# A change to a kernel

A Trainium2 kernel in Tile. Each change is traced through the code before it is run; then its result is given, and at the end why.

## The inputs

From the reference program:

~~~python
D_MODEL = 2048
BATCH = 1
SEQ = 256
DEPTH = 2
CHUNK = 64
Q_BLOCK = 128
HEAD_DIM = 128
N_HEADS = D_MODEL // HEAD_DIM
SB_HEADS = N_HEADS // 2
DIFF_HEADS = N_HEADS - SB_HEADS
SB_DIM = HEAD_DIM
DIFF_QK_DIM = HEAD_DIM // 2
DIFF_V_DIM = HEAD_DIM
ROT_DIM = DIFF_QK_DIM // 4
ROPE_THETA = 500000.0
SB_WIDTH = SB_HEADS * SB_DIM
DIFF_QK_WIDTH = DIFF_HEADS * 2 * DIFF_QK_DIM
DIFF_V_WIDTH = DIFF_HEADS * DIFF_V_DIM
MIX_WIDTH = SB_WIDTH + DIFF_V_WIDTH
IN_WIDTH = 3 * SB_WIDTH + 2 * DIFF_QK_WIDTH + DIFF_V_WIDTH
D_FF = (-(-8 * D_MODEL // 3) + 255) // 256 * 256
EPS = 1e-6
kernel_name = "stickbreak_diffattn_hybrid_encoder"
_drawn_inputs = setup_inputs
def setup_inputs(seed: int = 0) -> dict:
    key = jax.random.key(seed)
    ks = jax.random.split(key, 16)
    f32 = jnp.float32
    def nrm(k, shape, fan_in):
        return jax.random.normal(k, shape, f32) * (fan_in ** -0.5)
    def gain(k, shape):
        return 1.0 + 0.02 * jax.random.normal(k, shape, f32)
    return {
        "x": jax.random.normal(ks[0], (BATCH, SEQ, D_MODEL), f32),
        "w_in": nrm(ks[1], (DEPTH, D_MODEL, IN_WIDTH), D_MODEL),
        "w_o": nrm(ks[2], (DEPTH, MIX_WIDTH, D_MODEL), MIX_WIDTH),
        "sb_out_norm": gain(ks[3], (DEPTH, SB_HEADS, SB_DIM)),
        "diff_subln": gain(ks[4], (DEPTH, DIFF_HEADS, DIFF_V_DIM)),
        "lambda_q1": 0.1 * jax.random.normal(ks[5], (DEPTH, DIFF_QK_DIM), f32),
        "lambda_k1": 0.1 * jax.random.normal(ks[6], (DEPTH, DIFF_QK_DIM), f32),
        "lambda_q2": 0.1 * jax.random.normal(ks[7], (DEPTH, DIFF_QK_DIM), f32),
        "lambda_k2": 0.1 * jax.random.normal(ks[8], (DEPTH, DIFF_QK_DIM), f32),
        "pre_mix_norm": gain(ks[9], (DEPTH, D_MODEL)),
        "post_mix_norm": gain(ks[10], (DEPTH, D_MODEL)),
        "pre_ffn_norm": gain(ks[11], (DEPTH, D_MODEL)),
        "post_ffn_norm": gain(ks[12], (DEPTH, D_MODEL)),
        "w_gate": nrm(ks[13], (DEPTH, D_MODEL, D_FF), D_MODEL),
        "w_up": nrm(ks[14], (DEPTH, D_MODEL, D_FF), D_MODEL),
        "w_down": nrm(ks[15], (DEPTH, D_FF, D_MODEL), D_FF),
    }
def setup_inputs(seed=0):
    import zlib
    import numpy as np
    out = dict(_drawn_inputs(seed))
    spreads = {}
    factors = {'sb_out_norm': 3.381, 'diff_subln': 4.005, 'post_ffn_norm': 3.664}
    for name, (base, spread) in spreads.items():
        noise = np.random.default_rng([zlib.crc32(name.encode()), seed]).standard_normal(out[name].shape)
        drawn = base * np.exp(spread * noise) if base else spread * noise
        out[name] = __import__('jax').numpy.asarray(drawn.astype(out[name].dtype))
    for name, factor in factors.items():
        out[name] = (out[name] * factor).astype(out[name].dtype)
    return out
~~~

## The kernel

This version passes the check below. Parts that the changes do not touch are left out, as marked.

~~~python
import math
from contextlib import ExitStack, nullcontext
import concourse.bass as bass
import concourse.tile as tile
from concourse import mybir
from concourse._compat import with_exitstack
from concourse.masks import make_identity
F32 = mybir.dt.float32
F32R = mybir.dt.float32r
BF16 = mybir.dt.bfloat16
AF = mybir.ActivationFunctionType
ALU = mybir.AluOpType
AX = mybir.AxisListType
PSUM = bass.MemoryType.PSUM
P = 128
D = 2048
S = 256
L = 2
NT = S // P
# ... lines 20 to 22 left out
CW = 512
EPS = 1e-6
NEG = -1e30
# ... lines 26 to 57 left out
def lambda_init(layer):
    return 0.8 - 0.6 * math.exp(-0.3 * layer)
# ... lines 60 to 63 left out
def gate_order(c):
    if c in MORE_AT or c == MORE_AT[0] - 1:
        return MORE_ORDER
    return FIRST_ORDER if c == 0 else tuple(range(KT // 2))
def in_order(n):
    if n == 0:
        return tuple(range(KT // 2))
    return IN_LAST if n == len(PAIRS) - 1 else IN_ORDER
def weight_order():
    order = []
    def queue_pair(name, l, kp, c):
        order.append((name, l, kp, c))
# ... lines 76 to 78 left out
    for l in range(L):
        lay = {"in": {}, "o": {}, "gate": {}, "up": {}, "down": {}}
        for n, (ca, cb) in enumerate(PAIRS):
            for kp in in_order(n):
                lay["in"][ca, kp] = queue_pair("w_in", l, kp, ca)
                lay["in"][cb, kp] = queue_pair("w_in", l, kp, cb)
                if kp in IN_NOW[n]:
                    plain.add(lay["in"][cb, kp])
# ... lines 87 to 90 left out
        for c, kp in order_o:
            lay["o"][c, kp] = queue_pair("w_o", l, kp, c)
            if c == 3 and kp in O_SEVEN:
                own.add(lay["o"][c, kp])
            if c == 1 and kp in KP_O[:2]:
                plain.add(lay["o"][c, kp])
        aside[lay["o"][1, KP_O[1]]] = "sums"
        for c in range(FF // CW):
            for kp in gate_order(c):
                lay["gate"][c, kp] = queue_pair("w_gate", l, kp, c)
                lay["up"][c, kp] = queue_pair("w_up", l, kp, c)
                if kp in gate_sevens(c):
                    sevens.add(lay["up"][c, kp])
        for half in range(2):
# ... lines 105 to 108 left out
            for c, kp in order_d:
                lay["down"][c, kp] = queue_pair("w_down", l, kp, c)
                if c % 2 and kp in DOWN_SEVEN[half]:
                    sevens.add(lay["down"][c, kp])
        plan.append(lay)
    return order, plan, sevens, plain, own, aside
def weights_laid_out(inputs):
# ... lines 116 to 118 left out
    for o, (name, l, kp, c) in zip(out, order):
# ... lines 120 to 122 left out
class Rooms:
# ... lines 124 to 126 left out
    def __init__(self, tc, name):
# ... lines 128 to 130 left out
        self.sums = self.more("sums")
# ... lines 132 to 134 left out
    def end_of_sums(self):
        self.sums.release()
        self.sums = None
        self.late = self.more("late")
    def tile(self, *args, **kw):
        for tags, pool in ((self.PASSING, self.passing), (self.SUMS, self.sums), (self.LATE, self.late)):
            if kw["tag"] in tags:
                return pool.tile(*args, **kw)
        return self.lasting.tile(*args, **kw)
# ... lines 144 to 162 left out
):
    nc = tc.nc
    const = ctx.enter_context(tc.tile_pool(name="const", bufs=1))
    small = ctx.enter_context(tc.tile_pool(name="small", bufs=4))
# ... lines 167 to 170 left out
    def bank(name):
        return ps.tile([P, CW], F32, tag="b", bufs=3, name=name)
    def last_bank(name):
        return ps.tile([P, CW], F32, tag="o", bufs=1, name=name)
    def four_banks(odd, names):
        makers = (bank, bank, bank, last_bank) if odd else (acc_bank,) * 4
        return [make(n) for make, n in zip(makers, names)]
# ... lines 178 to 188 left out
    def fetch(upto):
        while len(raws) < min(upto, len(stream)):
            i = len(raws)
            for j in range(i, min(i + EARLY + 1, mix_raw[3])):
                if j in sevens and j not in sums:
                    summed(j)
            if i in sevens:
                raws.append(sums[i])
                continue
            if i + 1 in sevens:
                g = mix_raw[0].tile([P, 2, CW], F32, tag="G", bufs=mix_raw[1], name=f"G{i}")
                with not_ahead(i):
                    loads.append(nc.sync.dma_start(g, stream[i]))
                raws.append(g)
# ... lines 203 to 210 left out
            with not_ahead(i) if mixing else nullcontext():
                loads.append(nc.sync.dma_start(raw, stream[i]))
            raws.append(raw)
            if not mixing:
                usual.append((i, loads[-1]))
# ... lines 216 to 218 left out
    sums = {}
    def summed(i):
        sums[i] = mix_raw[0].tile([P, 2, CW], F32, tag="T", bufs=mix_raw[2], name=f"T{i}")
        with not_ahead(i):
            loads.append(nc.sync.dma_start(sums[i], stream[i]))
        nc.gpsimd.dma_start(sums[i][:, 0, :], stream[i - 1][:, 0, :], accum_op=ALU.add)
# ... lines 225 to 227 left out
    def mixed_weights(i):
# ... lines 229 to 254 left out
        if i in plain or i in own:
            with after_rests():
                nc.vector.tensor_tensor(out=u[:, 0, :], in0=g[:, 0, :], in1=u[:, 0, :], op=ALU.add)
# ... lines 258 to 260 left out
        t2 = u[:, 1, :]
        nc.vector.tensor_tensor(out=t2, in0=t2, in1=u[:, 0, :], op=ALU.subtract)
        nc.vector.tensor_tensor(out=g, in0=g, in1=t2.unsqueeze(1).to_broadcast([P, 2, CW]), op=ALU.add)
        split(th2, tl2, t2)
        split(th[:, 0:2, :], tl[:, 0:2, :], g)
        t2 = th2, tl2
        return {"b22": b22, "t1": t1, "t2": t2, "t3": t3, "t4": t4}
    def feed(upto):
        fetch(upto)
        while fed[0] < min(upto, len(stream)):
# ... lines 271 to 290 left out
            rests.append(rest)
    def rounded_next():
# ... lines 293 to 300 left out
        def rest(eng=nc.vector):
            r = eng.tensor_tensor(out=lo, in0=raw, in1=hi.bitcast(F32), op=ALU.subtract)
            if eng is nc.vector:
                rests.append(r)
# ... lines 305 to 329 left out
    kept = ctx.enter_context(tc.tile_pool(name="kept", bufs=1, space=bass.MemoryType.DRAM))
# ... lines 331 to 334 left out
    def load_x(t, h, src=None):
        cols = slice(h * D // 2, (h + 1) * D // 2)
        nc.sync.dma_start(xs[t][h], xv[t][:, cols] if src is None else src[:, t, cols])
    def put_away(nm, n):
        if n == 0:
            away.append(kept.tile([P, NT, D], F32, name=f"away_{nm}"))
# ... lines 341 to 349 left out
    def new_x_pool(nm):
        if x_pool[0] is not None:
# ... lines 352 to 357 left out
    spare = bank("spare")
# ... lines 359 to 361 left out
    ident = const.tile([P, P], F32, name="ident")
    make_identity(nc, ident)
# ... lines 364 to 368 left out
    lamsign = const.tile([P, L, 4], F32, name="lamsign")
    def late_constants(pool):
        negones = pool.tile([P, P], F32, tag="t2", name="negones")
        nc.gpsimd.dma_start(gains[:, 32:96], gain_columns[:, 32:96])
        nc.sync.dma_start(rope_sb, rope.rearrange("(t p) c -> p t c", p=P))
        nc.gpsimd.memset(negones, -1.0)
        nc.vector.tensor_copy(negone, negones)
        nc.gpsimd.affine_select(
            out=negones, in_=negones, compare_op=ALU.is_ge, fill=0.0, base=0, pattern=[[-1, P]], channel_multiplier=1
        )
        nc.vector.tensor_copy(negtri, negones)
        nc.vector.tensor_copy(ident16, ident)
        nc.gpsimd.memset(hidden, NEG)
        nc.gpsimd.affine_select(
            out=hidden, in_=hidden, compare_op=ALU.is_ge, fill=0.0, base=0, pattern=[[-1, P]], channel_multiplier=1
        )
        nc.gpsimd.memset(lamsign, 1.0)
    def lambdas():
        room = early_room([P, 2 * CW], "lams")
        lams = room[:, 0 : 4 * L * 64].rearrange("p (i c) -> p i c", i=4)
        lprod = room[:, 4 * L * 64 : 6 * L * 64].rearrange("p (i c) -> p i c", i=2)
        lsum = room[:, 6 * L * 64 : 6 * L * 64 + 2 * L].rearrange("p (i l) -> p i l", i=2)
        with in_turn():
            for i, v in enumerate((lambda_q1, lambda_k1, lambda_q2, lambda_k2)):
                nc.sync.dma_start(lams[:, i, :], v.rearrange("l d -> (l d)").partition_broadcast(P))
        yield 16
        for i in range(2):
            with after_rests():
                nc.vector.tensor_tensor(out=lprod[:, i, :], in0=lams[:, 2 * i, :], in1=lams[:, 2 * i + 1, :], op=ALU.mult)
            nc.vector.tensor_reduce(
                out=lsum[:, i, :], in_=lprod[:, i, :].rearrange("p (l d) -> p l d", l=L), axis=AX.X, op=ALU.add
            )
        nc.scalar.activation(lsum, lsum, AF.Exp)
        for l in range(L):
            c0 = 80 + l * NH
            with after_rests():
                nc.vector.tensor_scalar_mul(gains[:, c0 : c0 + NH], gains[:, c0 : c0 + NH], 1.0 - lambda_init(l))
            for q in range(2):
                col = lamsign[:, l, 2 * q + 1 : 2 * q + 2]
                nc.vector.tensor_tensor(out=col, in0=lsum[:, 1, l : l + 1], in1=lsum[:, 0, l : l + 1], op=ALU.subtract)
                nc.vector.tensor_scalar_add(col, col, -lambda_init(l))
        yield
    const.tile([P, LEVEL], F32, name="level")
    eps = const.tile([P, 1], F32, name="eps")
    nc.gpsimd.memset(eps, EPS)
    def rsqrt(dst, src, inv, nm):
        n = dst.shape[-1]
        m = small.tile([P, 2, 4], F32, tag="rsq", bufs=4, name=f"rsq_{nm}")
        u, ms = m[:, 0, 0:n], m[:, 1, 0:n]
        nc.scalar.activation(u, src, AF.Ln, scale=inv, bias=eps)
        nc.scalar.activation(dst, u, AF.Exp, scale=-0.5)
        nc.vector.tensor_scalar(out=ms, in0=src, scalar1=-0.5 * inv, scalar2=-0.5 * EPS, op0=ALU.mult, op1=ALU.add)
        if n == 1:
            newton(dst, u, ms)
            return
        nc.vector.tensor_tensor(out=u, in0=dst, in1=dst, op=ALU.mult)
        nc.vector.tensor_tensor(out=u, in0=u, in1=ms, op=ALU.mult)
        nc.vector.scalar_tensor_tensor(out=dst, in0=u, scalar=1.5, in1=dst, op0=ALU.add, op1=ALU.mult)
    def newton(y, u, ms):
        nc.vector.scalar_tensor_tensor(out=u, in0=y, scalar=ms, in1=y, op0=ALU.mult, op1=ALU.mult)
        nc.vector.scalar_tensor_tensor(out=y, in0=u, scalar=1.5, in1=y, op0=ALU.add, op1=ALU.mult)
    def turned_x(t, cg):
        pb = acc_bank(f"xT_ps{t}_{cg}")
        for j in range(4):
            nc.tensor.transpose(pb[:, j * P : (j + 1) * P], x_part(t, (cg * 4 + j) * P, P), ident)
        return pb
    def rounded_x(pb, t, cg, g0, tiles):
        for j in range(4):
            k = cg * 4 + j
            rounded = nc.scalar.activation(
                tiles[k][:, 0, t * P : (t + 1) * P], pb[:, j * P : (j + 1) * P], AF.Copy, scale=gains[:, g0 + k : g0 + k + 1]
            )
        return rounded
    def rest_of_x(pb, t, cg, g0, tiles, js=range(4)):
        for j in js:
            k = cg * 4 + j
            rest = nc.vector.scalar_tensor_tensor(
# ... lines 446 to 449 left out
                op0=ALU.mult,
# ... lines 451 to 453 left out
    def transposed(t, g0, tiles, cols=range(4)):
# ... lines 455 to 460 left out
    def squares_of(t, pool, nm, part, hs, behind=None):
        for h in hs:
            junk = pool.tile([P, CW], F32, tag="t2", name=f"junk_{nm}_{t}_{h}")
            with tc.issue_after(behind.ins) if behind else nullcontext():
                nc.scalar.activation(junk, x_part(t, h * CW, CW), AF.Square, accum_out=part[:, h : h + 1])
    def part_sums(t, nm):
        return small.tile([P, 4], F32, tag="ssp", name=f"ssp_{nm}_{t}")
    def inv_rms(t, pool, nm, parts=None, part=None):
        ss = small.tile([P, 1], F32, tag="ssx", name=f"ssx_{nm}_{t}")
        if part is None:
            part = part_sums(t, nm)
            if parts is None:
                squares_of(t, pool, nm, part, range(4))
        for h in range(4) if parts is not None else ():
            nc.scalar.activation(parts[h], parts[h], AF.Square, accum_out=part[:, h : h + 1])
        nc.vector.tensor_reduce(out=ss, in_=part, axis=AX.X, op=ALU.add)
        rs = small.tile([P, 3], F32, tag="rs", bufs=4, name=f"rs_{nm}_{t}")
# ... lines 478 to 483 left out
    def clear(n):
        return clock[0] >= burst[1] and (burst[0] is None or clock[0] + n <= burst[0])
    taken = []
    def banks_for(n, ticks, held=False):
        taken[:] = [until for until in taken if until > clock[0]]
        if len(taken) + n > 3 or not clear(ticks):
            return False
        taken.extend([math.inf if held else clock[0] + 2] * n)
        return True
    def give_back():
        taken[:] = [clock[0] + 1 if until == math.inf else until for until in taken]
    def start(gen, n=1):
        running.append([clock[0] + n, gen])
    def tick():
        clock[0] += 1
        for e in list(running):
            if e[0] <= clock[0]:
                try:
                    n = next(e[1])
                    e[0] = clock[0] + (PACE if n is None else n)
                except StopIteration:
                    running.remove(e)
    def run_until(done):
        while not done():
            tick()
    def unit(accs, stat, i, kp, toks, first, last, ahead=LOOKAHEAD):
        hi, lo = weights(i, ahead)
        for kk in range(2):
            tick()
            k = 2 * kp + kk
            for t in toks:
                st = stat[k]
                sh, sl = st[:, 0, t * P : (t + 1) * P], st[:, 1, t * P : (t + 1) * P]
# ... lines 517 to 520 left out
    def squared(pool, src, ssm, c, t, nm):
        junk = pool.tile([P, CW], F32, tag="t2", name=f"jm_{nm}_{t}_{c}")
        nc.scalar.activation(junk, src, AF.Square, accum_out=ssm[t][:, c : c + 1])
    def gained(src, mg, gpost, c, t):
        nc.vector.tensor_tensor(out=mg[t, c // 2][:, c % 2, :], in0=src, in1=gpost[:, c * CW : (c + 1) * CW], op=ALU.mult)
    def shared_added(acc, mg, c, t):
        m = mg[t, c // 2][:, c % 2, :]
        nc.vector.tensor_tensor(out=m, in0=acc, in1=m, op=ALU.add)
        return m
    def evac_sum(pool, acc, mg, ssm, gpost, c, t, nm, summed=False):
        src = acc if summed else shared_added(acc, mg, c, t)
        squared(pool, src, ssm, c, t, nm)
        gained(src, mg, gpost, c, t)
    def root_of(ssm, t, nm):
        tot = small.tile([P, 6], F32, tag="tot", name=f"tot_{nm}_{t}")
        three, most, half, ms, u, r = (tot[:, j : j + 1] for j in range(6))
        fourth = ssm[t][:, 3:4]
        nc.vector.tensor_reduce(out=three, in_=ssm[t][:, 0:3], axis=AX.X, op=ALU.add)
        nc.vector.tensor_scalar(out=most, in0=three, scalar1=1.0 / D, scalar2=EPS, op0=ALU.mult, op1=ALU.add)
        nc.vector.tensor_scalar(out=half, in0=three, scalar1=-0.5 / D, scalar2=-0.5 * EPS, op0=ALU.mult, op1=ALU.add)
        yield
        nc.scalar.activation(u, fourth, AF.Ln, scale=1.0 / D, bias=most)
        nc.scalar.activation(r, u, AF.Exp, scale=-0.5)
        nc.vector.tensor_scalar(out=ms, in0=fourth, scalar1=-0.5 / D, scalar2=half, op0=ALU.mult, op1=ALU.add)
        yield
        newton(r, u, ms)
        yield r
    def rescaled(mg, t, c, r):
        sl = x_part(t, c * CW, CW)
        nc.vector.scalar_tensor_tensor(out=sl, in0=mg[t, c // 2][:, c % 2, :], scalar=r, in1=sl, op0=ALU.mult, op1=ALU.add)
    def rescale(mg, ssm, t, nm, then=None, newest=None):
        halves = newest is not None
        *_, r = root_of(ssm, t, nm)
        if halves:
            xb = acc_bank(f"xb_{nm}")
            first = x_part(t, 0, CW)
            with tc.issue_after(newest[0].ins):
                nc.tensor.matmul(xb, ident, first, start=True, stop=False)
            turned = pool.tile([P, P], F32, tag="t2", name=f"r_{nm}")
            nc.scalar.activation(turned, ident, AF.Copy, scale=r)
            nc.tensor.matmul(xb, turned, mg[t, 0][:, 0, :], start=False, stop=True)
        for c in range(4):
            if halves and c == 0:
                continue
            if halves and c == 3:
                for a in (0, CW // 2):
                    sl = x_part(t, c * CW + a, CW // 2)
                    nc.vector.scalar_tensor_tensor(
                        out=sl, in0=mg[t, 1][:, 1, a : a + CW // 2], scalar=r, in1=sl, op0=ALU.mult, op1=ALU.add
# ... lines 570 to 573 left out
            if then is not None:
                then(t, c)
        if halves:
            nc.scalar.copy(first, xb)
            nc.scalar.dma_start(ov[t][:, 0:CW], first)
    def store(t, c):
        cols = slice(c * CW, (c + 1) * CW)
        nc.sync.dma_start(ov[t][:, cols], x_part(t, c * CW, CW))
    def norm_pair(pool, ob, mix, mixed, h0, gcol, nm):
        ss = small.tile([P, 4], F32, tag="oss", name=f"oss_{nm}")
        for i in range(4):
            junk = pool.tile([P, CW], F32, tag="t2", name=f"jo_{nm}_{i}")
            nc.scalar.activation(junk[:, 0:P], ob[:, i * P : (i + 1) * P], AF.Square, accum_out=ss[:, i : i + 1])
        yield
        rs = small.tile([P, 4], F32, tag="ors", name=f"ors_{nm}")
        rsqrt(rs, ss, 1.0 / P, nm)
        on = pool.tile([P, 4, P], F32, tag="t2", name=f"on_{nm}")
        nc.vector.tensor_tensor(
            out=on, in0=ob.rearrange("p (i d) -> p i d", i=4), in1=rs.unsqueeze(2).to_broadcast([P, 4, P]), op=ALU.mult
        )
        attending[0] -= 1
        yield
        yield
        while (nm[0] == "s" and pool.late is None) or not banks_for(1, 2):
            yield 1
# ... lines 599 to 602 left out
        pb = bank(f"oT_ps_{nm}")
        for i in range(4):
            nc.tensor.transpose(pb[:, i * P : (i + 1) * P], on[:, i, :], ident)
        for j in range(2):
# ... lines 607 to 609 left out
            nc.vector.scalar_tensor_tensor(
# ... lines 611 to 614 left out
                op0=ALU.mult,
                op1=ALU.subtract,
            )
            mixed.add(h0 + j)
    def attend(pool, kind, l, g, st, mix, mixed):
        for hp in range(2):
            while (hp, 1) not in st["w"] or "v" not in st or attending[0] or not clear(4):
                yield 1
            attending[0] += 1
            nm = f"{kind}{l}_{g}_{hp}"
            ob = ps.tile([P, CW], F32, tag="o", bufs=1, name=f"o_{nm}")
            v = st["v"]
            for j in range(2):
                cols = slice((2 * hp + j) * P, (2 * hp + j + 1) * P)
                w = st["w"][hp, j]
# ... lines 630 to 634 left out
            yield
            h0 = g * 4 + 2 * hp
            g0 = (64 if kind == "sb" else 80) + l * NH + h0
            yield from norm_pair(pool, ob, mix, mixed, h0 + (0 if kind == "sb" else NH), g0, nm)
    def stick_weights(pool, l, g, st):
        q, k = st["q"], st["k"]
        for hp in range(2):
            nm = f"sb{l}_{g}_{hp}"
            while math.inf in taken or not banks_for(2, 10, True):
                yield 1
            za, zb = bank(f"za_{nm}"), bank(f"zb_{nm}")
            za3 = za.rearrange("p (h q) -> p h q", h=2)
            zb3 = zb[:, 0:S].rearrange("p (h q) -> p h q", h=2)
            for j in range(2):
                h = 2 * hp + j
# ... lines 650 to 660 left out
            for z, a_ in parts:
                nc.scalar.activation(a_, z, AF.Abs)
            nc.scalar.activation(a, a, AF.Exp, scale=-1.0)
            yield
            nc.scalar.activation(a, a, AF.Ln, bias=1.0)
            for z, a_ in parts:
                nc.vector.scalar_tensor_tensor(out=a_, in0=z, scalar=0.0, in1=a_, op0=ALU.max, op1=ALU.add)
            yield
            ah = pool.tile([P, 2 * (S + P)], F32R, tag="ah", bufs=1, name=f"ah_{nm}")
            nc.scalar.activation(ah, a, AF.Copy)
            al = pool.tile([P, 2 * (S + P)], F32R, tag="al", bufs=1, name=f"al_{nm}")
            nc.vector.tensor_tensor(out=al, in0=a, in1=ah.bitcast(F32), op=ALU.subtract)
            yield
            yield
            for i, p in enumerate((ah, al)):
                pa, pb = p[:, 0 : 2 * S], p[:, 2 * S : 2 * S + S]
                nc.tensor.matmul(za, negtri, pa, start=False, stop=False, skip_group_check=True)
                nc.tensor.matmul(
                    za3[:, :, P:S], negone, pb.rearrange("p (h q) -> p h q", h=2), start=False, stop=i == 1, skip_group_check=True
                )
                nc.tensor.matmul(zb[:, 0:S], negtri, pb, start=False, stop=i == 1, skip_group_check=True)
            tag = "w_late" if (g, hp) == (1, 1) else "w"
            while tag == "w_late" and pool.late is None:
                yield 1
            w = pool.tile([P, 2 * (S + P) if tag == "w" else 4 * S], F32, tag=tag, bufs=3 if tag == "w" else 1, name=f"w_{nm}")
            nc.scalar.activation(w[:, 0 : 2 * S], za, AF.Exp)
            nc.scalar.activation(w[:, 2 * S : 2 * S + S], zb[:, 0:S], AF.Exp)
            yield
            give_back()
            yield
            for j in range(2):
                st["w"][hp, j] = (
                    w[:, j * S : j * S + P],
# ... lines 694 to 772 stand in the diff
        rb = pool.tile([P, NH, 16], F32, tag="rb", bufs=1, name=f"rb_{nm}")
        def table(a, b):
            return rope_sb[:, t, a:b].unsqueeze(1).to_broadcast([P, NH, b - a])
        eng = nc.gpsimd
        eng.tensor_tensor(out=ra, in0=v16, in1=table(0, 16), op=ALU.mult)
        eng.tensor_tensor(out=rb[:, :, 0:8], in0=v16[:, :, 8:16], in1=table(16, 24), op=ALU.mult)
        eng.tensor_tensor(out=rb[:, :, 8:16], in0=v16[:, :, 0:8], in1=table(24, 32), op=ALU.mult)
        eng.tensor_tensor(out=v16, in0=ra, in1=rb, op=ALU.add)
    def opening(pool, accs, xT, stats, sums_of, settle):
        xr = []
        def load():
            kp = len(xr)
            xr.append(pool.tile([P, 2, S], F32, tag="tok", name=f"xr{kp}"))
            nc.sync.dma_start(xr[kp], x_columns[:, 2 * kp : 2 * kp + 2, :])
        opened = []
        def split(k):
            g, src = gains[:, k : k + 1], xr[k // 2][:, k % 2, :]
            if k == 0:
                with tc.high_priority(offset=URGENT):
                    opened.append(nc.vector.tensor_scalar(out=xT[k][:, 0, :], in0=src, scalar1=g, scalar2=None, op0=ALU.mult))
            else:
                nc.scalar.activation(xT[k][:, 0, :], src, AF.Copy, scale=g)
            nc.vector.scalar_tensor_tensor(
                out=xT[k][:, 1, :], in0=src, scalar=g, in1=xT[k][:, 0, :].bitcast(F32), op0=ALU.mult, op1=ALU.subtract
            )
        xr.append(pool.tile([P, 2, S], F32, tag="tok", name="xr0"))
        nc.scalar.dma_start(gains[:, 0:32], gain_columns[:, 0:32])
        nc.scalar.dma_start(xr[0][:, 0, :], x_columns[:, 0, :])
        nc.scalar.dma_start(xr[0][:, 1, :], x_columns[:, 1, :])
        both = []
        for i in range(2):
            both.append((
                wpool.tile([P, 2, CW], F32, tag="raw", bufs=4, name=f"raw{i}"),
# ... lines 806 to 808 left out
            raws.append(both[i][0])
        for kk in range(2):
            for i in range(2):
                loads.append(nc.sync.dma_start(raws[i][:, kk, :], stream[i][:, kk, :]))
# ... lines 813 to 838 left out
    def first_stats(pool, rs):
        parts = []
        for t in range(NT):
            for h in range(0, 4, 2):
                both = early_room([P, 2, CW], f"x0_{t}_{h}")
                for j in (h, h + 1):
                    parts.append(both[:, j - h, :])
# ... lines 846 to 850 left out
                yield
    def scales(rs):
        for t in range(NT):
            nc.vector.tensor_scalar_mul(rs[t][:, 1:2], rs[t][:, 0:1], 1.0 / math.sqrt(P))
            nc.vector.tensor_scalar_mul(rs[t][:, 2:3], rs[t][:, 0:1], 1.0 / 8.0)
    def eight_in(accs, xT, l, cc, kp, toks, first, last, ahead=LOOKAHEAD):
        ws = [weights(plan[l]["in"][c, kp], ahead) for c in cc]
        for kk in range(2):
            for t in toks:
                tick()
                st = xT[2 * kp + kk]
                stat = (st[:, 0, t * P : (t + 1) * P], st[:, 1, t * P : (t + 1) * P])
                for col, (hi, lo) in enumerate(ws):
                    product(accs[2 * t + col], stat, (hi[:, kk, :], lo[:, kk, :]), first and kk == 0, last and kk == 1)
    def pair_forms(pool, spool, bufs, tiles, kp, nm, **kw):
        f = pool.tile([P, 2, S], F32, tag="t2", name=f"f{nm}_{kp}")
        for kk in range(2):
            st = tiles[2 * kp + kk]
            nc.vector.tensor_tensor(out=f[:, kk, :], in0=st[:, 0, :].bitcast(F32), in1=st[:, 1, :].bitcast(F32), op=ALU.add)
        return token_sums(pool, spool, bufs, f[:, 0, 0:P], f[:, 1, 0:P], f[:, 0, P:S], f[:, 1, P:S], f"{nm}_{kp}", **kw)
    def mixer_in(pool, l, rs, xT, mix, mixed, began):
        heads = {}
        forms, forms_o = {}, {}
        mix_pool[0], heads_pool[0] = pool.sums, pool
        def sums_of(kp):
            forms[kp] = pair_forms(pool, pool.sums, len(IN_SEVEN), xT, kp, f"in{l}")
        for n, cc in enumerate(PAIRS):
# ... lines 878 to 881 left out
            def settle(t):
                with tc.high_priority(offset=URGENT):
                    for col, c in enumerate(cc):
                        kind, g = divmod(c, 2)
                        src = banks[2 * t + col]
                        if alone:
                            if t + col:
                                src = added_alone(src, w, t, col, w[(0, 0, 2, 3)[2 * t + col]])
                        elif w is not None:
                            src = w[:, 2 * t + col, :]
                            nc.vector.tensor_tensor(out=src, in0=banks[2 * t + col], in1=src, op=ALU.add)
                        st = heads.setdefault((kind // 3, g), {"w": {}, "pT": {}, "scored": 0})
                        if kind in (2, 5):
                            if t == 0:
                                st["half"] = pool.tile([P, NT, CW], F32, tag="v", bufs=2, name=f"v{l}_{c}")
                            nc.scalar.activation(st["half"][:, t, :], src, AF.Copy, scale=rs[t][:, 0:1])
                            if t == 1:
                                st["v"] = st["half"]
                            continue
                        by = {0: 1, 1: 0, 3: 2, 4: 0}[kind]
                        tok = pool.tile([P, CW], F32, tag="tok", name=f"tok{l}_{c}_{t}")
                        nc.scalar.activation(tok, src, AF.Copy, scale=rs[t][:, by : by + 1])
                        if kind in (3, 4):
                            rotate(pool, tok, t, f"{l}_{c}_{t}")
                        toks[c, t] = tok
            def flip(c, toks):
                kind, g = divmod(c, 2)
                st = heads[kind // 3, g]
                before = {(0, 0): (1, 0), (0, 1): (1, 1)}.get((kind // 3, g))
                while before and heads[before]["scored"] < 2:
                    yield 1
                key = "q" if kind in (0, 3) else "k"
                tT = st[key] = pool.tile([P, 4, S], F32, tag="qk", bufs=4, name=f"{key}T{l}_{c}")
                for t in range(NT):
                    while not banks_for(1, 2):
                        yield 1
                    pb = bank(f"qkT_ps{l}_{c}_{t}")
                    for j in range(4):
                        nc.tensor.transpose(pb[:, j * P : (j + 1) * P], toks[c, t][:, j * P : (j + 1) * P], ident)
                    nc.scalar.copy(tT[:, :, t * P : (t + 1) * P], pb.rearrange("p (h q) -> p h q", h=4))
                    yield 2
                st[key + "done"] = True
                if "qdone" in st and "kdone" in st:
                    if kind < 3:
# ... lines 926 to 933 stand in the diff
                start(lambdas())
            else:
                kps = in_order(n)
                extra = None
                burst[0] = clock[0] + 4 * kps.index(mine[0]) if mine and not alone else None
                if alone:
                    open_sums[0] = True
                    w = pool.tile([P, 4, CW], F32, tag="gpost", bufs=1, name=f"w{l}_{n}")
                    at = [plan[l]["in"][c, kp] for kp in kps[:2] for c in cc]
                    def between(t):
                        eight_in(banks, xT, l, cc, kps[2], (t,), False, False, 2)
                    w = [w[:, i, :] for i in range(4)]
                    sevens_alone(banks, forms, xT, kps[:2], at, w, between)
                    kps = kps[3:]
                    ahead = list(KP_O[:2])
                for j, kp in enumerate(kps):
                    first, last = j == 0 and not alone, j == len(kps) - 1
                    if n == 0 and 2 <= j < 2 + len(IN_SEVEN):
                        sums_of(IN_SEVEN[j - 2])
                    if n == 0 and 3 <= j < 7:
                        put_away(f"in{l}", j - 3)
                    if kp in mine and not alone:
                        if extra is None:
                            assert math.inf not in taken
                            extra = four_banks(True, [f"{q}_in{l}_{n}" for q in ("p1", "p6", "p7", "q5")])
                        seven_in(banks, extra, forms[kp], xT, l, cc, kp, kp == mine[0], kp == mine[-1])
                        if kp == mine[-1]:
                            burst[:] = None, clock[0] + SETTLE
                            w = pool.tile([P, 4, CW], F32, tag="gpost", bufs=1, name=f"w{l}_{n}")
                            with tc.high_priority(offset=URGENT):
                                shared_part(extra, [w[:, i, :] for i in range(4)])
                            if n + 2 < len(PAIRS):
                                burst[0] = clock[0] + 4 * (len(kps) - 1 - j) + 4 * IN_ORDER.index(IN_NOW[n + 1][0])
# ... lines 967 to 990 left out
    def sevens_alone(banks, sums, tiles, kps, at, w, between):
# ... lines 992 to 994 left out
        for n, kp in enumerate(kps):
# ... lines 996 to 998 left out
            s1, s2, s3, s4 = sums[kp]
            first = n == 0
            jobs.append({
# ... lines 1002 to 1004 left out
                "p6": (x22, s2, m["t2"], first, False),
# ... lines 1006 to 1010 left out
        def run(*todo):
            for n, job in enumerate(todo):
# ... lines 1013 to 1015 left out
        def kept_part(j, bank):
            with tc.high_priority(offset=URGENT):
                nc.scalar.copy(w[j], bank)
# ... lines 1019 to 1034 left out
    def added_alone(acc, w, t, col, to):
        nc.vector.tensor_tensor(
            out=to, in0=acc, in1=w[3 if t and col else 1], op=ALU.subtract if (t, col) == (1, 0) else ALU.add
        )
        return to
    def seven_in(banks, extra, sums, xT, l, cc, kp, first, last):
        hi, lo = weights(plan[l]["in"][cc[0], kp], LOOKAHEAD)
        m = weights(plan[l]["in"][cc[1], kp], LOOKAHEAD)
        seven_products(banks, extra, sums, *pair_blocks(xT, kp), hi, lo, m, first, last)
# ... lines 1044 to 1046 left out
    def load_gain(pool, v, nm, gp=None):
        if gp is None:
# ... lines 1049 to 1059 left out
    def token_sums(pool, spool, bufs, a11, a12, a21, a22, nm, tags=("sh", "sl")):
        s = pool.tile([P, 4, P], F32, tag="t2", name=f"s{nm}")
        nc.vector.tensor_tensor(out=s[:, 0, :], in0=a21, in1=a22, op=ALU.add)
# ... lines 1063 to 1065 left out
        if spool is None:
# ... lines 1067 to 1074 left out
    def seven_products(banks, extra, sums, a11, a12, a22, hi, lo, m, first, last):
        s1, s2, s3, s4 = sums
        p1, p6, p7, q5 = extra
        todo = (
# ... lines 1079 to 1082 left out
            (p6, s2, m["t2"], first, last),
# ... lines 1084 to 1086 left out
        for n, job in enumerate(todo):
# ... lines 1088 to 1090 left out
    def shared_part(extra, w):
        p1, p6, p7, q5 = extra
        nc.scalar.copy(w[0], p1)
        nc.vector.tensor_tensor(out=w[1], in0=p6, in1=w[0], op=ALU.subtract)
        nc.vector.tensor_tensor(out=w[2], in0=p7, in1=w[1], op=ALU.subtract)
        nc.vector.tensor_tensor(out=w[1], in0=q5, in1=w[1], op=ALU.add)
        return nc.vector.tensor_tensor(out=w[3], in0=q5, in1=w[2], op=ALU.subtract)
    def lo_last(banks, tiles, ws, kp, toks, first, last, kks=range(2)):
        for kk in kks:
            st = tiles[2 * kp + kk]
            for t in toks:
                tick()
                stat = (st[:, 0, t * P : (t + 1) * P], st[:, 1, t * P : (t + 1) * P])
                two = banks[2 * t : 2 * t + 2]
                for part, j, n in ((1, 0, 0), (0, 0, 1), (0, 1, 2)):
                    for a, w in zip(two, ws):
                        nc.tensor.matmul(a, stat[part], w[j][:, kk, :], start=first and kk + n == 0, stop=last and kk == 1 and n == 2)
    def passage(pool, accs, extra, mg, ssm, gpost, nm, g0, xT, idx, late_unit, names, eight):
# ... lines 1109 to 1116 left out
        with tc.manual_schedule(engines=by_hand):
            last_units(0, (0, 1))
            nc.scalar.copy(m[0], p1)
# ... lines 1120 to 1122 left out
            nc.vector.tensor_tensor(out=m[1], in0=q5, in1=m[1], op=ALU.add)
            nc.vector.tensor_tensor(out=m[3], in0=q5, in1=m[2], op=ALU.subtract)
            for c in (2, 3):
                nc.vector.tensor_tensor(out=accs[c, 1], in0=accs[c, 1], in1=m[c], op=ALU.add)
# ... lines 1127 to 1142 left out
            rests_next.append(rounded_next())
# ... lines 1144 to 1147 left out
            rests_next.append(rounded_next())
            squared(pool, accs[2, 1], ssm, 2, 1, nm)
            rests_next.pop(0)()
            rests_next.append(rounded_next())
# ... lines 1152 to 1161 left out
            r.append(next(root))
            rescaled(mg, 1, 0, r[1])
            pb.append(turned_x(1, 0))
# ... lines 1165 to 1169 left out
            rests_next.append(rounded_next())
            eight(banks, 0, (1,), True, False, (0,), 0)
            pb.append(turned_x(0, 1))
# ... lines 1173 to 1176 left out
            rests_next.append(rounded_next())
            rest_of_x(pb[2], 0, 1, g0, xT)
            pb.append(turned_x(1, 1))
# ... lines 1180 to 1186 left out
    for l in range(L):
# ... lines 1188 to 1193 left out
        nm = f"o{l}"
        mg = {}
        ssm = [small.tile([P, 4], F32, tag="ssm", name=f"ssm_o{l}_{t}") for t in range(NT)]
# ... lines 1197 to 1209 left out
        for n, (c, kp) in enumerate(units[6:]):
# ... lines 1211 to 1218 left out
            if kp == KP_O[-1]:
                for t in range(NT):
                    src = added_alone(accs[c, t], w, t, c, w[2 * t + c]) if t + c else accs[c, t]
                    squared(pool, src, ssm, c, t, nm)
                    gained(src, mg, gpost, c, t)
# ... lines 1224 to 1273 left out
        for tag, bufs, shape in (
            ("sh", len(SEVEN), [P, 4, P]),
            ("Th", 2, [P, 3, CW]),
            ("sl", len(SEVEN), [P, 4, P]),
            ("G", 3, [P, 2, CW]),
            ("T", 4, [P, 2, CW]),
# ... lines 1280 to 1292 left out
        def turned(c):
            for t in range(NT):
                pb = (acc_bank if c % 2 else bank)(f"actT_ps{l}_{c}_{t}")
                for j in range(4):
                    nc.tensor.transpose(pb[:, j * P : (j + 1) * P], results[c][t][:, j * P : (j + 1) * P], ident)
                nc.scalar.copy(act[c][:, :, t * P : (t + 1) * P], pb.rearrange("p (k q) -> p k q", k=4))
            yield
        def pair_sums(kp):
            f = pool.tile([P, 2, S], F32, tag="t2", name=f"f{l}_{kp}")
            for kk in range(2):
                st = xT[2 * kp + kk]
                nc.vector.tensor_tensor(out=f[:, kk, :], in0=st[:, 0, :].bitcast(F32), in1=st[:, 1, :].bitcast(F32), op=ALU.add)
# ... lines 1305 to 1311 left out
        for c in range(FF // CW):
# ... lines 1313 to 1316 left out
            for n, kp in enumerate(order, 0 if c else 2):
# ... lines 1318 to 1334 left out
                if kp == mine[-1]:
                    w = [pool.tile([P, CW], F32, tag="t2", name=f"w{j}_{l}_{c}") for j in range(4)]
# ... lines 1337 to 1340 left out
                    else:
                        held[:] = end, 2 if second is None else 1
            if c == 0:
                act.append(act_room(0))
            if c < LAST:
                act.append(act_room(c + 1))
# ... lines 1347 to 1351 left out
            for t in range(NT):
                with ending():
                    nc.vector.tensor_tensor(out=w[2 * t], in0=banks[2 * t], in1=w[2 * t], op=ALU.add)
                nc.scalar.activation(w[2 * t], w[2 * t], AF.Silu, scale=rs[t][:, 0:1])
            for t in range(NT):
                with ending():
                    nc.vector.tensor_tensor(out=banks[2 * t + 1], in0=banks[2 * t + 1], in1=w[2 * t + 1], op=ALU.add)
            for t in range(NT):
                nc.vector.scalar_tensor_tensor(
                    out=results[c][t], in0=banks[2 * t + 1], scalar=rs[t][:, 0:1], in1=w[2 * t], op0=ALU.mult, op1=ALU.mult
# ... lines 1362 to 1364 left out
        mix_pool[0] = new_x_pool(f"sums{l}")
# ... lines 1366 to 1370 left out
        ssm = [small.tile([P, 4], F32, tag="ssm", name=f"ssm_d{l}_{t}") for t in range(NT)]
        nkp = FF // P // 2
        for half in range(2):
            split, forms = {}, {}
            mine = DOWN_SEVEN[half]
            def prep(kp):
                if kp in split or kp >= nkp:
                    return
                src = act[kp // 2][:, 2 * (kp % 2) : 2 * (kp % 2) + 2, :]
                jh = dn.tile([P, 2, S], F32R, tag="jh", bufs=4, name=f"jh{l}_{half}_{kp}")
                nc.scalar.activation(jh, src, AF.Copy)
                jl = dn.tile([P, 2, S], F32R, tag="jl", bufs=4, name=f"jl{l}_{half}_{kp}")
                nc.vector.tensor_tensor(out=jl, in0=src, in1=jh.bitcast(F32), op=ALU.subtract)
                split[kp] = (jh, jl)
                if kp in mine:
                    a11, a12, a21, a22 = src[:, 0, 0:P], src[:, 1, 0:P], src[:, 0, P:S], src[:, 1, P:S]
# ... lines 1387 to 1390 left out
            def down(kp, toks):
# ... lines 1392 to 1395 left out
                for kk in range(2):
# ... lines 1397 to 1399 left out
                    for t in toks:
                        sh, sl = jh[:, kk, t * P : (t + 1) * P], jl[:, kk, t * P : (t + 1) * P]
                        for c, (hi, lo) in zip(cc, ws):
                            nc.tensor.matmul(accs[c, t], sh, hi[:, kk, :], start=first, stop=False, skip_group_check=open_sums[0])
                            nc.tensor.matmul(accs[c, t], sh, lo[:, kk, :], start=False, stop=False, skip_group_check=open_sums[0])
                        for c, (hi, lo) in zip(cc, ws):
                            nc.tensor.matmul(accs[c, t], sl, hi[:, kk, :], start=False, stop=last, skip_group_check=open_sums[0])
            def down_seven(kp):
# ... lines 1408 to 1410 left out
                a11, a12, a22 = ((jh[:, kk, cols], jl[:, kk, cols]) for kk, cols in ((0, slice(0, P)), (1, slice(0, P)), (1, slice(P, S))))
# ... lines 1412 to 1417 left out
            for kp in range(nkp - tail):
# ... lines 1419 to 1431 left out
                if kp == mine[-1]:
# ... lines 1433 to 1438 left out
                    if open_sums[0]:
                        for c in cc:
                            nc.vector.tensor_tensor(out=accs[c, 1], in0=accs[c, 1], in1=mg[1, half][:, c % 2, :], op=ALU.add)
            if half == 1:
                xT = None
            if by_hand:
# ... lines 1445 to 1447 left out
                def late_unit(n, t):
                    c, kp = DOWN_LATE[n]
                    jh, jl = split[kp]
                    for kk in range(2):
                        tick()
                        cols = slice(t * P, (t + 1) * P)
# ... lines 1454 to 1509 left out
def _rope_table():
# ... lines 1511 to 1514 left out
    return np.concatenate([cos, cos, -sin, sin], axis=1).astype(np.float32)
def kernel(**inputs):
# ... lines 1517 to 1524 left out
    feeds += list(zip(("x_columns", "gain_columns"), _columns(inputs)))
    feeds += [("weights_in_turn", weights_laid_out({k: _np.asarray(v) for k, v in inputs.items()}))]
    for name, a in feeds:
        arrays[f"in_{name}_dram"] = a
        args.append(nc.dram_tensor(f"in_{name}_dram", a.shape, _mybir.dt.from_np(a.dtype), kind="ExternalInput").ap())
    for i, (shape, dtype) in enumerate(_OUTS):
        dt = _mybir.dt.from_np(_np.dtype(dtype))
        args.append(nc.dram_tensor(f"out_{i}_dram", shape, dt, kind="ExternalOutput").ap())
# ... lines 1533 to 1535 left out
    got = tuple(r.results[0][f"out_{i}_dram"] for i in range(len(_OUTS)))
    return got[0]
~~~

## The check

Each version is built for the chip and then run in the instruction-level simulator with its race detector on. The run must end, and the outputs must be finite and agree with the reference within bounds. A version can fail by a data race, a semaphore race, a deadlock, NaN or inf, wrong values, a read of memory that it has not written, or a refusal by the build. The simulator fills memory that was never written with NaN and refuses most reads of bytes that still belong to an earlier tile. Tile gives a tile its slot at its first write; tiles of one tag take their slots in the order in which the code first writes them, while other ready work may be reordered; a deadlock over slots is found when the kernel is built.

## Change 1, to the kernel above

~~~diff
--- before.py
+++ after.py
@@ -694,79 +694,89 @@
                     w[:, j * S + P : (j + 1) * S],
                     w[:, 2 * S + j * P : 2 * S + (j + 1) * P],
                 )
-    def diff_weights(pool, l, g, st, j):
+    def diff_weights(pool, l, g, st):
         q, k = st["q"], st["k"]
+        first_row = {(0, 0): 0, (0, 1): P, (1, 0): 3 * P, (1, 1): None}
+        def scores(sc, j, m, qt):
+            n = (qt + 1) * P
+            if first_row[j, qt] is None:
+                return sc[2][:, m * S : m * S + n]
+            return sc[m][:, first_row[j, qt] : first_row[j, qt] + n]
         for hp in range(2):
-            h = 2 * hp + j
-            nm = f"df{l}_{g}_{h}"
-            while math.inf in taken or not banks_for(2, 4, True):
+            nm = f"df{l}_{g}_{hp}"
+            while math.inf in taken or not banks_for(3, 4, True):
                 yield 1
-            sc = [bank(f"s{m}_{nm}") for m in range(2)]
-            for qt in range(2):
-                for m in range(2):
+            sc = [bank(f"s{m}_{nm}") for m in range(3)]
+            above = ((0, 0), (0, 1), (1, 0), (1, 1))
+            below = ((1, 1), (0, 0), (0, 1), (1, 0))
+            for pair in zip(above, below):
+                for m, (j, qt) in enumerate(pair):
                     r = slice(m * 64, (m + 1) * 64)
+                    h = 2 * hp + j
                     nc.tensor.matmul(
-                        sc[m][:, qt * P : qt * P + (qt + 1) * P],
+                        scores(sc, j, m, qt),
                         q[r, h, qt * P : (qt + 1) * P],
                         k[r, h, 0 : (qt + 1) * P],
                         start=True,
                         stop=True,
                     )
-            mx = small.tile([P, 4], F32, tag="mx", name=f"mx_{nm}")
+            mx = [small.tile([P, 4], F32, tag="mx", name=f"mx_{nm}_{j}") for j in range(2)]
+            for n, blocks in enumerate((slice(1, 6, 4), slice(1, 6, 4), slice(3, 8, 4))):
+                nc.vector.memset(sc[n][0:64, :].rearrange("p (b c) -> p b c", c=64)[:, blocks, :], NEG)
             for m in range(2):
-                blk = sc[m][0:64, 0 : S + S].rearrange("p (b c) -> p b c", c=64)[:, 1:6:4, :]
-                nc.vector.memset(blk, NEG)
+                nc.vector.memset(sc[m][0:64, 7 * 64 :], NEG)
+            for j in range(2):
+                for m in range(2):
+                    for qt in range(2):
+                        c = 2 * qt + m
+                        nc.vector.tensor_reduce(
+                            out=mx[j][:, c : c + 1], in_=scores(sc, j, m, qt), axis=AX.X, op=ALU.max, negate=True
+                        )
+            yield
+            es, sums = [], []
+            for j in range(2):
+                es.append(pool.tile([P, 2, S + P], F32, tag="a", bufs=2, name=f"e_{nm}_{j}"))
+                sums.append(small.tile([P, 4], F32, tag="sm", name=f"sm_{nm}_{j}"))
+                for m in range(2):
+                    for qt in range(2):
+                        c = 2 * qt + m
+                        nc.scalar.activation(
+                            es[j][:, m, qt * P : qt * P + (qt + 1) * P],
+                            scores(sc, j, m, qt),
+                            AF.Exp,
+                            bias=mx[j][:, c : c + 1],
+                            accum_out=sums[j][:, c : c + 1],
+                        )
+            yield
+            give_back()
+            for e, sm in zip(es, sums):
+                nc.vector.reciprocal(sm, sm)
+                nc.vector.tensor_tensor(out=sm, in0=sm, in1=lamsign[:, l, :], op=ALU.mult)
                 for qt in range(2):
-                    nc.vector.tensor_reduce(
-                        out=mx[:, 2 * qt + m : 2 * qt + m + 1],
-                        in_=sc[m][:, qt * P : qt * P + (qt + 1) * P],
-                        axis=AX.X,
-                        op=ALU.max,
-                        negate=True,
+                    cs = slice(qt * P, qt * P + (qt + 1) * P)
+                    nc.vector.tensor_scalar_mul(e[:, 0, cs], e[:, 0, cs], sm[:, 2 * qt : 2 * qt + 1])
+                    nc.vector.scalar_tensor_tensor(
+                        out=e[:, 0, cs],
+                        in0=e[:, 1, cs],
+                        scalar=sm[:, 2 * qt + 1 : 2 * qt + 2],
+                        in1=e[:, 0, cs],
+                        op0=ALU.mult,
+                        op1=ALU.add,
                     )
             yield
-            e = pool.tile([P, 2, S + P], F32, tag="a", bufs=2, name=f"e_{nm}")
-            sm = small.tile([P, 4], F32, tag="sm", name=f"sm_{nm}")
-            for m in range(2):
-                for qt in range(2):
-                    c = 2 * qt + m
-                    nc.scalar.activation(
-                        e[:, m, qt * P : qt * P + (qt + 1) * P],
-                        sc[m][:, qt * P : qt * P + (qt + 1) * P],
-                        AF.Exp,
-                        bias=mx[:, c : c + 1],
-                        accum_out=sm[:, c : c + 1],
-                    )
             yield
-            give_back()
-            nc.vector.reciprocal(sm, sm)
-            nc.vector.tensor_tensor(out=sm, in0=sm, in1=lamsign[:, l, :], op=ALU.mult)
-            for qt in range(2):
-                cs = slice(qt * P, qt * P + (qt + 1) * P)
-                nc.vector.tensor_scalar_mul(e[:, 0, cs], e[:, 0, cs], sm[:, 2 * qt : 2 * qt + 1])
-                nc.vector.scalar_tensor_tensor(
-                    out=e[:, 0, cs],
-                    in0=e[:, 1, cs],
-                    scalar=sm[:, 2 * qt + 1 : 2 * qt + 2],
-                    in1=e[:, 0, cs],
-                    op0=ALU.mult,
-                    op1=ALU.add,
-                )
-            yield
-            yield
-            while not banks_for(1, 2):
+            w = pool.tile([P, 2 * (S + P)], F32, tag="w", bufs=3, name=f"pT_{l}_{g}_{hp}")
+            for j, e in enumerate(es):
+                while not banks_for(1, 2):
+                    yield 1
+                tp = bank(f"pT_{nm}_{j}")
+                for b in range(3):
+                    nc.tensor.transpose(tp[:, b * P : (b + 1) * P], e[:, 0, b * P : (b + 1) * P], ident)
+                wj = w[:, j * (S + P) : (j + 1) * (S + P)]
+                nc.scalar.copy(wj, tp[:, 0 : S + P])
                 yield 1
-            tp = bank(f"pT_{nm}")
-            for b in range(3):
-                nc.tensor.transpose(tp[:, b * P : (b + 1) * P], e[:, 0, b * P : (b + 1) * P], ident)
-            if hp not in st["pT"]:
-                st["pT"][hp] = pool.tile([P, 2 * (S + P)], F32, tag="w", bufs=3, name=f"pT_{l}_{g}_{hp}")
-            w = st["pT"][hp]
-            wj = w[:, j * (S + P) : (j + 1) * (S + P)]
-            nc.scalar.copy(wj, tp[:, 0 : S + P])
-            yield 1
-            st["w"][hp, j] = tuple(wj[:, b * P : (b + 1) * P] for b in range(3))
-        st["scored"] += 1
+                st["w"][hp, j] = tuple(wj[:, b * P : (b + 1) * P] for b in range(3))
+        st["scored"] += 2
     def rotate(pool, tok, t, nm):
         v16 = tok.rearrange("p (h d) -> p h d", d=64)[:, :, 0:16]
         ra = pool.tile([P, NH, 16], F32, tag="ra", bufs=1, name=f"ra_{nm}")
@@ -926,8 +936,7 @@
                         start(stick_weights(pool, l, g, st))
                         start(attend(pool, "sb", l, g, st, mix, mixed))
                     else:
-                        for j in range(2):
-                            start(diff_weights(pool, l, g, st, j), 1 + 3 * j)
+                        start(diff_weights(pool, l, g, st))
                         start(attend(pool, "df", l, g, st, mix, mixed))
             if n == 0 and l == 0:
                 opening(pool, banks, xT, first_stats(pool, rs), sums_of, settle)
~~~

### Trace

1. The diff, hunk by hunk.
- Hunk 1, head: `diff_weights` loses `j` and handles both heads of a pair; `first_row` and `scores` place eight score blocks in three tag "b" banks; `banks_for(3, 4, True)`; the matmul order changes.
- Hunk 1, mask and max: five memsets of `NEG`, two `mx` tiles, eight reduces.
- Hunk 1, softmax: two `es` tiles (tag "a", bufs=2), two `sm` tiles, `give_back()`.
- Hunk 1, tail: `w` (tag "w", bufs=3) per `hp`, `tp` per `j`, `st["scored"] += 2`.
- Hunk 2: one generator is started, with delay 1, in place of two.

2. Layout from `scores`, banks of 512 fp32 columns, n = 128 for qt 0 and 256 for qt 1.
- (j0,qt0): `sc[m]` 0:128. (j0,qt1): `sc[m]` 128:384. (j1,qt0): `sc[m]` 384:512.
- (j1,qt1): `sc[2]` 0:256 for m=0, 256:512 for m=1.
Do blocks overlap or leave a bank? They are disjoint and end at 512. `above` covers all four (j,qt) for m=0 and `below` all four for m=1, so each block read by a reduce or an Exp has one writer. Every matmul is `start=True, stop=True`; the Trainium skill, PSUM — Partial Sum Buffer, states that the first-matmul flag clears written-bits and leaves data, so neighbouring blocks survive.

3. Masks. The hidden part is queries 0:64 of a tile against its last 64 keys.
- (j0,qt0): columns 64:128, block 1. (j0,qt1): 320:384, block 5. `slice(1, 6, 4)` gives 1 and 5 on `sc[0]`, `sc[1]`.
- (j1,qt0): 448:512, the memset of `sc[m][0:64, 7 * 64 :]`.
- (j1,qt1): 192:256 and 448:512 of `sc[2]`, blocks 3 and 7; `slice(3, 8, 4)` gives exactly these.
All are VectorE fp32 writes into PSUM, issued after the matmuls and before the reduces. The mask is complete.

4. Row tiles. `r = slice(m * 64, (m + 1) * 64)` puts m=0 on array rows 0:64 and m=1 on rows 64:128: two row tiles. Issue order by hand, with row tile and bank:
1. m0 (0,0) → `sc[0]` 0:128
2. m1 (1,1) → `sc[2]` 256:512
3. m0 (0,1) → `sc[0]` 128:384
4. m1 (0,0) → `sc[1]` 0:128
5. m0 (1,0) → `sc[0]` 384:512
6. m1 (0,1) → `sc[1]` 128:384
7. m0 (1,1) → `sc[2]` 0:256
8. m1 (1,0) → `sc[1]` 384:512

In the old code each bank had one row tile: `sc[m]` took only rows `m`. Now `sc[2]` is written by matmul 2 from the upper row tile and matmul 7 from the lower, both on all 128 output partitions, so in every quadrant of that bank.

5. Does anything order matmul 2 against matmul 7? The PSUM page cited above states that different row tiles cannot access one bank at the same time, that software must synchronise them, and that such a pair raises the collision error. The Trainium skill, TensorE: Matmul & The Clock Gate, states that matmuls start and end in program order but that matmuls of different row groups run concurrently; end order puts the end of 2 before the end of 7, not before its start. Between two TensorE instructions Tile gives queue order only. The columns are disjoint, so no data dependency joins them. No semaphore, no other engine's access to `sc[2]` and no `yield` stands between 2 and 7: the memsets come after matmul 8.

6. Do the matmuls between close the gap? Matmuls 4 and 6 use the same row tile as 2 and stand before 7. If a row tile streams one matmul at a time and starts are in order, 7 starts after 6 starts, which is after 2 and 4 have streamed. The order `below` looks arranged for this spacing. But a matmul's drain into PSUM overlaps the next fill, and spacing is timing, not a wait on the completion of 2. The Trainium skill does not say that intervening matmuls of the same row tile count as the synchronisation it demands. On the printed lines the two writes to `sc[2]` have no completion wait between them, on every `hp`, `g` and layer.

7. Bank bookkeeping. `banks_for(3, 4, True)` needs `len(taken) + 3 <= 3`, so `taken` must be empty after pruning; finite entries expire at `clock + 2`, and held ones are released by `give_back()`. All three "b" slots are then held from the matmuls to the Exps. Can another "b" tile be written in between? `flip`, `norm_pair` and `stick_weights` all ask `banks_for` and are refused while three entries are infinite. `four_banks(True, ...)` asserts `math.inf not in taken`. The hold runs over two bare yields as before, with the same `clear(4)`; `PACE` and the tick counts are left out. The hold length is unchanged, so the burst guard covers it equally.

8. Slot cycles. The Exps free `sc[0..2]` and need both "a" slots (bufs=2). Trip hp=0: `e_0`, `e_1` are written, banks freed, then `tp` for j=0 and j=1 take "b" slots and the transposes release both `e`. Trip hp=1: the matmuls need three "b" slots; the two `tp` are released by `nc.scalar.copy(wj, ...)`, which needs only a "w" slot, and the new `e` tiles follow the transposes already issued. Nothing waits backwards. The tag of `a` in `stick_weights` is left out; if it is "a", a stick tile written after both `es` waits for the transposes, which need a bank while that generator holds two of three, leaving one. `mx` and `sm` have four slots in `small` and two live per trip.

9. Tag "w", bufs=3. `w` is first written at the j=0 copy; one tile per `hp`, as before. Its release comes from the `attend` matmuls, started once `(hp, 1)` is in `st["w"]`, now set one tick after the j=1 copy and after `(hp, 0)`. `wj` offsets 0 and 384 fill 768 columns. `st["scored"] += 2` meets `heads[before]["scored"] < 2` at the end of the one generator. Column index `c = 2 * qt + m` matches `lamsign[:, l, :]` as in the old code, so values agree.

10. Weighing. Layout, masks, indices and space close. A slot deadlock or the burst assertion from shifted ticks is possible but is not shown by the printed lines. The one structural fault is bank `sc[2]`, written from two row tiles with no completion wait; the spacing of step 6 may be accepted as order, which leaves a real chance of a pass. The forecast is a PSUM bank conflict reported as a data race at the first `diff_weights` trip.

Verdict before the run: it fails with a data race (chance of passing: 40 in 100).

### Result

The version failed with a data race.

~~~text
PsumBankConflict: PSUM bank conflict (core 0): PE WRITE(s2_df0_0_0_950) and the earlier PE WRITE(s2_df0_0_0_950) both use PSUM bank 0, partitions 0-31, and nothing orders them: the earlier instruction is PE instruction #392 and engine PE is only synchronized with PE instructions through #372. PSUM collision: two Tensor Engine matmuls from different row tiles (stationary operands at SBUF partitions 64 and 0, tiling mode 64x128) write the same PSUM bank quadrant (partitions 0-127 and 0-127) without ordering. The PE array runs different row tiles of one tiling mode concurrently; on trn2 this is NRT error 1004 (PSUM_COLLISION) at 4 or more fp32 columns per matmul and silently wrong sums at 1-2 columns.
Prior Instruction I-952 :  PE Matmult wait:S[Activation_49]>=79 out=[dt.float32@s2_df0_0_0_950_set+256:[[512, 128], [1, 256]]] in=[dt.float32@kT0_8_881_set+65792:[[1024, 64], [1, 256]], dt.float32@qT0_6_850_set+65920:[[1024, 64], [1, 128]]] start_tensor_calc=True stop_tensor_calc=True tile_size=(64, 128) tile_position=(64, 0) 
Current Instruction I-957 :  PE Matmult out=[dt.float32@s2_df0_0_0_950_set:[[512, 128], [1, 256]]] in=[dt.float32@kT0_8_881_set+256:[[1024, 64], [1, 256]], dt.float32@qT0_6_850_set+384:[[1024, 64], [1, 128]]] start_tensor_calc=True stop_tensor_calc=True tile_size=(64, 128) tile_position=(0, 0) 
~~~

## Trying a fix

Steps 4 to 6 found this: I-952 (`tile_position=(64, 0)`, `s2_df0_0_0_950` offset 256) is matmul 2, I-957 (`tile_position=(0, 0)`, offset 0) matmul 7. A completion wait between them is one repair; masking block 7 after matmul 2 supplies it through VectorE.

~~~diff
--- before.py
+++ after.py
@@ -721,6 +721,8 @@
                         stop=True,
                     )
+                    if (m, j, qt) == (1, 1, 1):
+                        nc.vector.memset(sc[2][0:64, 7 * 64 :], NEG)
             mx = [small.tile([P, 4], F32, tag="mx", name=f"mx_{nm}_{j}") for j in range(2)]
-            for n, blocks in enumerate((slice(1, 6, 4), slice(1, 6, 4), slice(3, 8, 4))):
+            for n, blocks in enumerate((slice(1, 6, 4), slice(1, 6, 4), slice(3, 4))):
                 nc.vector.memset(sc[n][0:64, :].rearrange("p (b c) -> p b c", c=64)[:, blocks, :], NEG)
             for m in range(2):
~~~

The memset waits for matmul 2, and matmul 7 waits for the memset, since Tile serializes two engines on one bank even at disjoint columns. Matmul 7 writes only columns 0:256, so the mask at 448:512 survives; block 3 is masked afterwards. `sc[0]` and `sc[1]` keep one row tile each. No slot is added. What remains is a fault hidden behind this one, such as another race or wrong values. Chance of passing: 84 in 100.

The patched version passed the check.

The run confirms the cure: `sc[2]` keeps its two row tiles, but matmul 7 now waits for a VectorE write that waited for matmul 2. The narrowed `slice(3, 4)` only drops a second write of block 7 and was not tested alone. No other race and no wrong values were hidden behind the conflict in this run; the patched version was not run on a chip.

## Why change 1 failed

The rule comes from the Trainium skill, PSUM — Partial Sum Buffer: different row tiles must not write one bank quadrant together, and software has to synchronise them. Queue order and matmuls in between are not that order; a wait on completion is. In the starting kernel `sc[m]` took only rows m, which protected it.

On a chip such an overlap gives error 1004 at 256 columns; whether the spacing prevents the overlap there was not run.

The trace in hindsight. Steps 4 and 5 decided it and hold. One slip has no bearing on the verdict: step 7 says that `four_banks(True, ...)` asserts, but `assert math.inf not in taken` stands in `mixer_in` before that call. The result settles step 6's doubt for the checker: the intervening matmuls do not count as order. Step 7 rested on left-out `PACE` and tick counts, and step 8 left open the tag of `a` in `stick_weights`; the patched version keeps both as they were and passed, so neither the assertion nor a slot deadlock arises. Its pass also bears out the values claimed in steps 3 and 9, which the failing run had not reached, since the patch keeps the layout, the masked blocks and the indices.

To carry over. When a change repacks matmul outputs into PSUM banks and the operands are sliced at different start partitions, list for each bank and 32-partition quadrant the row tiles that write it. Disjoint columns and matmuls spaced apart in the queue do not order two row tiles on one bank quadrant. Give each row tile its own bank where there is room; where two row tiles of one tiling mode have to share a bank quadrant, the later write needs a wait on the completion of the earlier one or an explicit drain. Under Tile, another engine's access to the bank between the two writes is one way to get it.
